# A change to a kernel

A Trainium2 kernel in raw Bass. Each change is traced through the code before it is run; then its result is given, and at the end why.

## The inputs

From the reference program:

~~~python
D_MODEL = 1024
BATCH = 1
SEQ = 1024
DEPTH = 2
RG_WIDTH = D_MODEL // 2
RG_BLOCKS = 8
RG_BLOCK = RG_WIDTH // RG_BLOCKS
CONV_WIDTH = 4
RG_C = 8.0
GLA_HEADS = 4
GLA_VDIM = D_MODEL // 2
GLA_KDIM = GLA_VDIM // 2
GLA_HK = GLA_KDIM // GLA_HEADS
GLA_HV = GLA_VDIM // GLA_HEADS
GLA_LOWRANK = 16
GLA_GATE_TAU = 16.0
GLA_CHUNK = 64
EVEN_IN = 2 * RG_WIDTH + 2 * GLA_KDIM + 2 * GLA_VDIM + GLA_LOWRANK
MIX_WIDTH = RG_WIDTH + GLA_VDIM
FOX_HEADS = 16
FOX_HD = D_MODEL // FOX_HEADS
FOX_BLOCK = 128
ODD_IN = 4 * D_MODEL + FOX_HEADS
D_FF = 4 * D_MODEL
N_EVEN = (DEPTH + 1) // 2
N_ODD = DEPTH // 2
ALPHA = (2 * DEPTH) ** 0.25
BETA = (8 * DEPTH) ** -0.25
LN_EPS = 1e-5
RMS_EPS = 1e-6
DEPTH_2 = 1
D_MIX = D_MODEL
D_A = D_MIX // 2
D_B = D_MIX - D_A
HEADS_A = 4
HEAD_DIM_A = D_A // HEADS_A
HEADS_B = 8
CHUNK = 128
CONV_B_WIDTH = 31
D_FF_2 = 2816
CONV_F_WIDTH = 3
D_IN = 2 * D_A + 2 * D_B
DEEPNORM_ALPHA = (2.0 * DEPTH_2) ** 0.25
_first_inputs = second_inputs
def setup_inputs(seed=0):
    out = dict(first_inputs(seed))
    for name, value in second_inputs(seed + 1).items():
        if name != "x":
            out[name + "_2"] = value
    return out
def setup_inputs(seed=0):
    import zlib
    import numpy as np
    out = dict(_drawn_inputs(seed))
    spreads = {}
    factors = {'ev_conv_b': 2.803,
     'ev_rg_ba': 44.453,
     'ev_rg_bx': 31.743,
     'ev_gla_w_up': 2.748,
     'ev_gla_b_up': 8.0,
     'ev_gla_norm_g': 6.141,
     'od_b_f': 32.28,
     'od_q_norm_g': 8.0,
     'od_k_norm_g': 8.0,
     'mlp_b1': 3.722,
     'mlp_b2': 2.675,
     'ln1_g_2': 2.69}
    for name, (base, spread) in spreads.items():
        noise = np.random.default_rng([zlib.crc32(name.encode()), seed]).standard_normal(out[name].shape)
        drawn = base * np.exp(spread * noise) if base else spread * noise
        out[name] = __import__('jax').numpy.asarray(drawn.astype(out[name].dtype))
    for name, factor in factors.items():
        out[name] = (out[name] * factor).astype(out[name].dtype)
    return out
~~~

## The kernel

This version passes the check below. Parts that the changes do not touch are left out, as marked.

~~~python
from contextlib import ExitStack, contextmanager
import numpy as np
import concourse.bass as bass
from concourse import mybir
F32 = mybir.dt.float32
F32R = mybir.dt.float32r
ALU = mybir.AluOpType
ACT = mybir.ActivationFunctionType
P = 128
D = 1024
SEQ = 1024
HALF = 512
# ... lines 13 to 24 left out
NA, ND = 2, 4
CONV_B = 31
CONV_PAD = CONV_B - 1
class Tally:
# ... lines 29 to 32 left out
    def leave(self, count):
        assert self.j == self.per, (self.sem, self.j, self.per)
        self.n += count * self.per
        self.it, self.j = None, 0
    def wait_at(self, k):
        v = self.n + self.j + k
        if self.it is None:
            if v > 0:
                self.eng.wait_ge(self.sem, v)
        elif self.per == 0:
            if v > 0:
                self.eng.wait_ge(self.sem, v)
        else:
            assert v > 0, (self.sem, v)
            self.eng.wait_ge(self.sem, self.it * self.per + v)
# ... lines 48 to 89 left out
        self.after = {}
# ... lines 91 to 164 left out
FF_SLOT = {"p1": (0, 0), "p2": (0, 1), "p6": (1, 0), "p5": (3, 0), "p7": (2, 0), "p3": (2, 1), "p4": (3, 1)}
FF_ORDER = ("p1", "p2", "p6", "p5", "p7", "p3", "p4")
# ... lines 167 to 246 left out
PAST = {
    "fp_mm": ("od_w", 242), "fp_lo": ("od_wa", 114), "fp_hi": ("od_hi", 32), "fp_c": ("od_p", 128),
# ... lines 249 to 255 left out
    "f0_conv": ("z_ready", 2), "f0_silu": ("gla_sum", 8), "f0_f": ("od_pta", 128), "fy_free": ("fc_ready", 1),
# ... lines 257 to 291 left out
def build(nc, A, out):
    ctx = ExitStack()
    with ctx:
        base = 16512
        end = nc.sbuf_usable_end
        def at(name, shape, offset, dt=F32):
            size = int(np.prod(shape[1:])) * 4
            assert offset + size <= end, (name, offset + size, end)
# ... lines 300 to 349 left out
        def past(name, count):
            return S(name), (PAST[name][1] if name in PAST else 0) + count
# ... lines 352 to 359 left out
        assert n_ptile * P <= PV_W and n_prow <= 656
# ... lines 361 to 363 left out
        def vec(name, w=NK):
            if name not in vcol:
                vcol[name] = (sum(x for _, x in vcol.values()), w)
                assert vcol[name][0] + w <= 29 * NK
# ... lines 368 to 477 left out
            plan.add("sp", 1, tiles, len(SP_ITEMS))
# ... lines 479 to 613 left out
        def _(pe):
            w_ready = Tally(pe, S("w_ready"))
            a_free, d_free = Tally(pe, S("a_free")), Tally(pe, S("d_free"))
            ada_sum = Tally(pe, S("ada_sum"))
            done = S("gemm_done")
            turn = {"a": 0, "d": 0}
            def a_bank():
                b = turn["a"] % NA
                turn["a"] += 1
                a_free.take()
                return b
            def d_bank():
                b = NA + turn["d"] % ND
                turn["d"] += 1
# ... lines 628 to 739 left out
            def seven_products(last_up):
# ... lines 741 to 772 left out
                with rounds(pe, ROUNDS_S - 1, (w1, 2), (a_free, 4), (d_free, 28), (wc, 7), (hc, 7)):
# ... lines 774 to 777 left out
            def mlp(l):
# ... lines 779 to 831 left out
                if l == 0:
                    pe.wait_ge(S("t_free"), T_AT["u", 1, 1, 7] + 1)
                    with rounds(pe, 6, (w_ready, 8), (a_free, 8), (d_free, 16), (h_ready, 8), (ada_sum, 2)) as it:
# ... lines 835 to 866 left out
            def even():
# ... lines 868 to 930 left out
                for p in range(2):
                    if p == 0:
                        pe.wait_ge(S("wup_in"), 16)
                        a_free.wait_at(NA)
# ... lines 935 to 1003 left out
                    a_free.wait_at(NA)
# ... lines 1005 to 1205 left out
            def spatial(fresh):
# ... lines 1207 to 1210 left out
                def sp_d_bank():
# ... lines 1212 to 1214 left out
                    return NA + (turn_d[0] - 1) % 2
                def t_conv(h, *ts):
                    if h:
                        a_free.wait_at(NA)
# ... lines 1219 to 1313 left out
                        t_conv(1, 0, 1, 2, 3)
                w = []
                for h in range(2):
                    pe.wait_ge(S("ys_ready"), 4 + 4 * h)
                    for mh in range(2):
                        if h == 0:
                            w.append((tile(), tile()))
                        for t in range(4):
                            row_item(UL, h, t, w[mh], mh)
                            i = 4 * mh + t
                            if h and i >= 2:
                                t_u(5, 0, *((i - 2,) if i < 6 else (2 * i - 8, 2 * i - 7)))
            def ffn(fresh):
                ph = PH["ffn"]
                slots = [(WH[t[2]], WL[t[2]]) for t in ph["tiles"]]
                lo, hi = slice(0, HALF), slice(HALF, SEQ)
                moving = {"p1": (UH, UL, 0, lo), "p2": (UH, UL, 4, lo), "p4": (UH, UL, 4, hi), "p3": (UH, UL, 0, hi),
                          "p6": (US2H, US2L, 0, lo), "p5": (US1H, US1L, 0, lo), "p7": (US3H, US3L, 0, lo)}
                made = {"p6": "s2_lo", "p5": "s1_lo", "p7": "s3_lo", "p3": "s4_lo"}
                def up(h, m, fresh=None, turned={}):
                    if h == 0:
                        w_ready.take()
                    u_item(slots[m], h, fresh=fresh, between=lambda k: t_u(5, 1, *turned.get(k, ())))
                def product(r, name, b, start):
                    pe.wait_ge(*past("fp_lo", 7 * r + FF_NTH[name]))
                    xh, xl, k0, c = moving[name]
                    wh, wl = FPH[name], FPL[name]
                    for k in range(4):
                        if r == 0 and name in made:
                            pe.wait_ge(*past(made[name], k + 1))
                        w = slice(k * P, (k + 1) * P)
                        pe.matmul(bank(b), wh[:, w], xh[:, k0 + k, c], start=start and k == 0, stop=False, skip_group_check=True)
                        pe.matmul(bank(b), wh[:, w], xl[:, k0 + k, c], start=False, stop=False, skip_group_check=True)
                        mm = pe.matmul(bank(b), wl[:, w], xh[:, k0 + k, c], start=False, stop=(k == 3), skip_group_check=True)
                    mm.then_inc(S("fp_mm"), 1)
                def round_(r):
                    b = r % 2
                    if r >= 2:
                        pe.wait_ge(*past("fp_c", 4 * (r - 1)))
                    product(r, "p1", b, True)
                    if r:
                        pe.wait_ge(*past("fp_d", 3 * (r - 1) + 1))
                    product(r, "p2", 6, True)
                    pe.wait_ge(*past("fp_c", 4 * r + 1))
                    product(r, "p6", b, False)
                    if r:
                        pe.wait_ge(*past("fp_d", 3 * r))
                    product(r, "p5", 7, True)
                    pe.wait_ge(*past("fp_c", 4 * r + 2))
                    product(r, "p7", b, False)
                    pe.wait_ge(*past("fp_c", 4 * r + 3))
                    product(r, "p3", 7, False)
                    pe.wait_ge(*past("fp_d", 3 * r + 2))
                    product(r, "p4", b, False)
                def down(j, h, order):
                    s = j % 2
                    for i, (tb, mh) in enumerate(order):
                        n = 16 * j + 8 * h + i
                        if n < 8:
                            name, count = FD_ENTRY[n]
                            pe.wait_ge(*past(name, count))
                        else:
                            pe.wait_ge(*past("fd_add", n - 7))
                        o = bank(FD_BANK[n % 8])
                        x = slice(tb * P, (tb + 1) * P)
                        wh, wl = WDH[s][mh], WDL[s][mh]
                        pe.wait_ge(*past("fd_w", 2 * j + 2 if h or order != BY_COLUMN[0] else 2 * j + mh + 1))
                        for k in range(2):
                            if i == 0:
                                pe.wait_ge(*past("fd_lo", 4 * j + 2 * h + k + 1))
                            c = slice(k * HALF, (k + 1) * HALF)
                            pe.matmul(o, FSH[s][:, k, x], wh[:, c], start=(k == 0), stop=False)
                            pe.matmul(o, FSL[s][:, k, x], wh[:, c], start=False, stop=False)
                            mm = pe.matmul(o, FSH[s][:, k, x], wl[:, c], start=False, stop=(k == 1))
                        mm.then_inc(S("fd_mm"), 1)
                up(0, 0, fresh)
                up(0, 1)
                t_u(5, 1, 0, 1)
                up(0, 2, None, {2: (2,), 5: (3,)})
                up(0, 3, None, {2: (4,), 5: (5,)})
# ... lines 1394 to 1401 stand in the diff
                    for h in range(2):
                        down(j, h, (BY_BLOCK if last else BY_COLUMN)[h])
            even()
            mlp(0)
            odd(2)
            mlp(1)
            spatial(4)
            ffn(5)
        @block.scalar
        def _(act):
            gd = Tally(act, S("gemm_done"))
            chain = Chain(act, S("act_chain"))
            mine = Tally(act, S("a_free"), NA)
            turn = [0]
            half = lambda h: slice(h * HALF, (h + 1) * HALF)
            col = lambda t, j: t[:, j:j + 1]
            def a_bank():
                gd.take()
                turn[0] += 1
                return bank((turn[0] - 1) % NA)
            def settle():
                act.sem_inc(S("turns"), 1)
            def free(ins):
                ins.then_inc(S("a_free"), 1)
                mine.skip()
            ada_step = Tally(act, S("ada_step"), 6 * NK)
            ada_row = lambda l, j, k, n: A["ada_w"][l, j].rearrange("(k p) m -> p k m", p=P)[:, k:k + n, :]
            def block_stds(h):
                act.wait_ge(S("nv"), nv_done[0] + 1)
                nv_done[0] += 1
                act.activation(RS[:, 4 * h:4 * h + 4], MV8[:, 4 * h:4 * h + 4, 1], ACT.Sqrt, bias=EPSL[:, :])\
                    .then_inc(S("ns"), 1)
            nv_done = [0]
            def squares(t, waste, sem, count):
                act.wait_ge(S(sem), count)
                chain.done(act.activation(waste, X[:, t, :], ACT.Square, bias=MV8[:, t, 0:1], scale=-1.0,
                                          accum_out=MV8[:, t, 1:2]))
            def root(out, squared):
                act.activation(out, squared, ACT.Sqrt, bias=EPSL[:, :], scale=1.0 / D).then_inc(S("ns"), 1)
            def share_norm(n):
                act.wait_ge(S("nmr"), SHARED_NORMS.index(n) + 1)
                for t in (2, 3):
                    act.activation(X[:, t, :], X[:, t, :], ACT.Identity, bias=NMX[:, t:t + 1],
                                   scale=RS[:, t:t + 1]).then_inc(S("xa"), 1)
            def t_take(key):
                act.wait_ge(S("t_done"), T_AT[key] + 1)
                return bank(T_BANK[T_AT[key]])
            def t_u(n, h, *ks):
                ug, ub = (MOD[:, 0, 8:16], MOD[:, 0, 0:8]) if n == 0 else norm_vec(n)
                for k in ks:
                    b = t_take(("u", n, h, k))
                    act.activation(UH[:, k, half(h)], b, ACT.Identity, bias=col(ub, k), scale=col(ug, k))
                    if n == 5 and (h == 0 or k < 4):
                        raw = RS1[:, k, :] if h else RS2[:, k, :] if k < 4 else RS4[:, k - 4, :]
                        act.activation(raw, b, ACT.Identity, bias=col(ub, k), scale=col(ug, k)).then_inc(S("t_free"), 1)
                        continue
                    act.activation(b, b, ACT.Identity, bias=col(ub, k), scale=col(ug, k)).then_inc(S("t_free"), 1)
            def t_rows(n, *js):
                for j in js:
                    b = t_take(("x", n, j))
                    act.activation((XG, XB)[j // 2][n][:, half(j % 2)], b, ACT.Copy).then_inc(S("t_free"), 1)
            def t_gate(g):
                for j in range(2):
                    b = t_take(("g", g, j))
                    act.activation(GROW[:, half(j)], b, ACT.Copy).then_inc(S("t_free"), 1)
            act.sem_inc(S("a_free"), NA)
            ev_wa, ev_wx = A["ev_rg_wa"][0], A["ev_rg_wx"][0]
            def gate_blocks(c):
                for w, t in ((ev_wa, WGA), (ev_wx, WGX)):
                    for i in range(2):
                        act.dma_start(t[64 * i:64 * i + 64, 64 * i:64 * i + 64],
                                      w[bass.ds(2 * c + i, 1), :, :].rearrange("a p n -> (a p) n"))\
                            .then_inc(S("wg_in"), 16)
            act.wait_ge(S("prow_zero"), 1)
            rest = []
            for n, ap in prow.items():
                at_row = 0
                while at_row < ap.shape[0]:
                    r = pcol[n] + at_row
                    k = min(ap.shape[0] - at_row, P - r % P)
# ... lines 1482 to 1505 left out
            def even():
                go = Tally(act, S("gla_o"))
                def ev_bank(key):
                    gd.wait_at(EV_AT[key] + 1)
                    turn[0] += 1
                    return bank((turn[0] - 1) % NA)
# ... lines 1512 to 1665 left out
            def seven_products():
# ... lines 1667 to 1671 left out
                def relu(q, b1):
                    up.take()
                    settle()
                    turn[0] += 1
                    r = HR[q][:, :]
                    free(act.activation(r, bank((turn[0] - 1) % NA), ACT.Relu, bias=b1))
# ... lines 1678 to 1965 left out
            def spatial():
                block_stds(1)
                def sp_bank(key):
                    gd.wait_at(SP_AT[key] + 1)
                    turn[0] += 1
                    return bank((turn[0] - 1) % NA)
# ... lines 1972 to 2085 left out
            def ffn():
# ... lines 2087 to 2089 left out
                def first_item(h, m):
                    act.wait_ge(S("gemm_done"), item0 + 4 * h + m + 1)
                    b = bank(turn[0] % NA)
                    turn[0] += 1
                    c = m if m < 2 else 20 + m
                    if h:
                        act.wait_ge(*past("f0_conv", 4))
# ... lines 2097 to 2102 left out
                                         scale=taps("conv_f_w_2", c, 2))
                    free(ins)
                def first_silu(h, m):
                    act.wait_ge(*past("f0_conv", 4 * h + m + 1))
                    if h:
                        act.wait_ge(*past(f"f_sent{m}", 16))
                    act.activation(FO[m][:, :], bank(2 + m), ACT.Silu).then_inc(S("f0_silu"), 1)
                def s_hi(n, k):
                    sem, count = {3: ("s3_raw", k + 1), 2: ("s2_raw", k + 1), 4: ("s4_raw", k + 1), 1: ("s4_lo", k + 1)}[n]
                    act.wait_ge(*past(sem, count))
                    if n == 4:
                        act.wait_ge(S("gemm_done"), item0 + 8)
                    out = UH[:, k, HALF:SEQ] if n == 4 else {3: US3H, 2: US2H, 1: US1H}[n][:, k, :]
                    raw = {3: RS3, 2: RS2, 4: RS4, 1: RS1}[n][:, k, :]
                    act.activation(out, raw, ACT.Copy).then_inc(S(f"s{n}_hi"), 1)
                src = {"p1": RAW[0][:, 0:HALF], "p2": RAW[0][:, HALF:D], "p3": RAW[1][:, HALF:D], "p6": FT2[:, :],
                       "p5": FT1[:, :], "p7": FPR["p7"][:, :], "p4": FPR["p4"][:, :]}
                def w_hi(r, name):
                    if r == 0:
                        act.wait_ge(S("gemm_done"), item0 + 5 + FF_SLOT[name][0])
                    else:
                        act.wait_ge(*past("fp_mm", 7 * (r - 1) + FF_NTH[name]))
                    sem, count = {"p1": ("f_ra", 16 * (r + 1)), "p2": ("f_ra", 16 * (r + 1)), "p3": ("f_rb", 16 * (r + 1)),
                                  "p6": ("ft2", r + 1), "p5": ("ft1", r + 1), "p7": ("ft3", r + 1), "p4": ("ft4", r + 1)}[name]
                    act.wait_ge(*past(sem, count))
                    act.activation(FPH[name][:, :], src[name], ACT.Copy).then_inc(S("fp_hi"), 1)
                def copy(r, nth, out, b):
                    act.wait_ge(*past("fp_mm", 7 * r + nth))
                    act.activation(out, bank(b), ACT.Copy).then_inc(S("fp_c"), 1)
                def tap_2(r, m, z, b):
                    c = r + FF_PLAIN + 22 * m
                    act.activation(bank(b), z, ACT.Identity, bias=taps("conv_f_b_2", c), scale=taps("conv_f_w_2", c, 2))\
                        .then_inc(S("fp_y"), 1)
                z = [ZZ[m, h][:, 2:2 + HALF] for m in range(2) for h in range(2)]
                def last_gate(r):
                    if r:
                        act.wait_ge(*past("fp_cv", 4 * r))
                    copy(r, 7, z[1], r % 2)
                    act.wait_ge(*past("fp_c", 4 * r + 4))
                    if r:
                        act.wait_ge(*past("fp_s", 2 * r))
                    tap_2(r, 0, z[1], 3)
                def silu(r, h):
                    act.wait_ge(*past("fp_cv", 4 * r + (4 if h else 1)))
                    act.wait_ge(*past(f"f_sent{h}", 16 * (2 + r)))
                    act.activation(FO[h][:, :], bank(2 + h), ACT.Silu).then_inc(S("fp_s"), 1)
                def f_hi(j):
                    act.wait_ge(*past("f_raw", 16 * (j + 1)))
                    if j == 1:
                        act.wait_ge(*past("fp_mm", 7 * _R + 6))
                    elif j >= 2:
                        act.wait_ge(*past("fd_mm", 16 * (j - 1)))
                    else:
                        act.wait_ge(*past("fp_mm", 7 * _R + 4))
                    for h in range(2):
                        for k in range(2):
                            act.activation(FSH[j % 2][:, k, half(h)], FRAW[:, k, half(h)], ACT.Copy).then_inc(S("fd_hi"), 1)
                act.wait_ge(*past("fy_free", 1))
                first_item(0, 0)
                t_u(5, 1, 0, 1)
                first_item(0, 1)
                t_u(5, 1, 2, 3, 4, 5)
                first_item(0, 2)
                t_u(5, 1, 6, 7)
                first_item(0, 3)
                first_silu(0, 0)
                first_silu(0, 1)
                for k in range(4):
                    s_hi(3, k)
                first_item(1, 0)
                w_hi(0, "p1")
                w_hi(0, "p2")
                for k in range(4):
                    s_hi(2, k)
                first_item(1, 1)
                w_hi(0, "p6")
                first_item(1, 2)
                first_silu(1, 0)
                first_item(1, 3)
                w_hi(0, "p5")
# ... lines 2183 to 2189 stand in the diff
                for r in range(FF_ROUNDS):
# ... lines 2191 to 2215 stand in the diff
                    if nxt:
                        w_hi(r + 1, "p5")
                        w_hi(r + 1, "p7")
                        w_hi(r + 1, "p3")
                    act.wait_ge(*past("fp_d", 3 * r + 3))
                    if r:
                        act.wait_ge(*past("fp_f", 2 * r))
                    tap_2(r, 1, z[2], 4)
                    tap_2(r, 1, z[3], 5)
                f_hi(0)
                last_gate(_R)
                silu(_R, 1)
                for j in range(1, FF_DOWN):
                    f_hi(j)
                def end_normed(t):
                    act.wait_ge(S("end_r"), t + 1)
                    act.activation(X[:, t, :], X[:, t, :], ACT.Identity, bias=NMX[:, t:t + 1],
                                   scale=RS[:, t:t + 1]).then_inc(S("end_x"), 1)
                for t in range(NT):
                    squares(t, WASTE[:, :], "end_mean", t + 1)
                    root(RS[:, t:t + 1], MV8[:, t:t + 1, 1])
                    if 1 <= t <= END_POOL:
                        end_normed(t - 1)
            even()
            mlp(0)
            odd()
            mlp(1)
            spatial()
            ffn()
        @block.vector
        def _(dve):
            gd = Tally(dve, S("gemm_done"))
            ns = Tally(dve, S("ns"))
            af = Tally(dve, S("a_free"), NA)
            mine = Tally(dve, S("d_free"), ND)
            chain = Chain(dve, S("dve_chain"))
            ada_in, ada_step = [Tally(dve, S(f"ada_in{i}")) for i in range(3)], Tally(dve, S("ada_step"))
            turn = [0]
            half = lambda h: slice(h * HALF, (h + 1) * HALF)
            def d_bank():
                gd.take()
                turn[0] += 1
                return bank(NA + (turn[0] - 1) % ND)
            def free(ins):
                ins.then_inc(S("d_free"), 1)
                mine.skip()
            def ada_add(out, w, k, signal=None):
                c = CS[:, k:k + 1]
                if k == 0:
                    ins = dve.tensor_scalar(out, w, c, None, ALU.mult)
                else:
                    ins = dve.scalar_tensor_tensor(out=out, in0=w, scalar=c, in1=out, op0=ALU.mult, op1=ALU.add)
                ins.then_inc(S("ada_step"), 1)
                ada_step.take()
                if k == NK - 1:
                    dve.sem_inc(S("ada_sum"), 1)
            def add_x(order, between=None):
                for i, (tb, mh) in enumerate(order):
                    b = d_bank()
                    x = X[:, tb, half(mh)]
                    free(dve.tensor_tensor(x, b, x, ALU.add))
                    if between is not None:
                        between(i)
            def stats(*tbs, each=False):
                mine.wait_at(0)
                for tb in tbs:
                    for e in range(2):
                        ins = dve.bn_stats(BST8[:, tb, 6 * e:6 * e + 6], X[:, tb, half(e)])
                chain.done(ins)
                for tb in tbs:
                    ins = dve.bn_aggr(MV8[:, tb, :], BST8[:, tb, :])
                    if each or tb % 4 == 3:
                        ins.then_inc(S("nv"), 1)
            def added(tb, mh, b):
                x = X[:, tb, half(mh)]
                return dve.tensor_tensor_reduce(out=x, in0=b, in1=x, scale=1.0, scalar=0.0, op0=ALU.add, op1=ALU.add,
                                                accum_out=BST8[:, tb, mh:mh + 1])
            def mean(tb, sem, count, signal):
                dve.wait_ge(S(sem), count)
                dve.tensor_scalar(MV8[:, tb, 0:1], BST8[:, tb, 0:1], BST8[:, tb, 1:2], 1.0 / D, ALU.add, ALU.mult)\
# ... lines 2296 to 2421 left out
            def even():
# ... lines 2423 to 2465 left out
                def ev_bank(key):
                    gd.wait_at(EV_AT[key] + 1)
                    turn[0] += 1
                    return bank(NA + (turn[0] - 1) % ND)
# ... lines 2470 to 2646 left out
            def seven_products():
# ... lines 2648 to 2672 left out
                def products(after):
                    for i in range(28):
                        prod.take()
                        turn[0] += 1
                        x = into[i // 4][:, i % 4, :]
                        free(dve.tensor_tensor(x, bank(NA + (turn[0] - 1) % ND), x, ALU.add))
# ... lines 2679 to 2956 left out
            def spatial():
                taps, turn_d = [0], [0]
                def sp_bank(key):
                    gd.wait_at(SP_AT[key] + 1)
                    turn_d[0] += 1
                    return bank(NA + (turn_d[0] - 1) % 2)
# ... lines 2963 to 3111 left out
            def ffn():
# ... lines 3113 to 3117 left out
                def first_conv(h, m):
# ... lines 3119 to 3125 left out
                    if h:
                        ins.then_inc(S("f0_conv"), 1)
                        return
                    fch.done(ins)
                    dve.tensor_copy(FZ[:, m, 0:2], FZ[:, m, HALF:HALF + 2]).then_inc(S("f0_conv"), 1)
                    dve.wait_ge(*past("f0_conv", 4 * h + m + 1))
                def first_f(h, m):
                    dve.wait_ge(*past("f0_silu", 2 * h + m + 1))
                    dve.wait_ge(*past("f0_conv", 4 * h + m + 3))
# ... lines 3135 to 3150 left out
                def t1_t2(r):
# ... lines 3152 to 3155 left out
                    else:
                        dve.wait_ge(*past("fp_lo", 7 * (r - 1) + 4))
# ... lines 3158 to 3276 left out
                        gated(r - 1, 1)
                    conv(r, 0, 0, 1, 1)
                    if r + 1 < FF_ROUNDS:
                        t1_t2(r + 1)
                    if 2 <= r < 2 + FF_RES // 2:
                        residual(2 * r - 4)
                        residual(2 * r - 3)
                    sum_(r, 5, 1, 1, r % 2, 3)
                    if r + 1 < FF_ROUNDS:
                        t3(r + 1)
                    sum_(r, 6, 1, 0, 7, 2)
                    if r == _R:
                        f_lo(0, 0, 0)
                        f_lo(0, 0, 1)
                    conv(r, 1, 0, 2, 2)
                    conv(r, 1, 1, 3, 3)
                    gated(r, 0)
                f_lo(0, 1, 0)
                f_lo(0, 1, 1)
                conv(_R, 0, 1, 4, 4)
                gated(_R, 1)
                dve.wait_ge(*past("x5", FF_RES))
                for j in range(FF_DOWN - 1):
                    for h in range(2):
                        for i, (tb, mh) in enumerate(BY_COLUMN[h]):
                            x = X[:, tb, half(mh)]
                            fd_free(dve.tensor_tensor(x, fd_bank(), x, ALU.add))
                            if h and i % 2:
                                f_lo(j + 1, i // 4, i // 2 % 2)
                for i in range(8):
                    end_add(0, i)
                    if i in (2, 4, 6):
                        end_mean(i // 2 - 1, 1)
                    elif i == 5:
                        inverse(0)
                    elif i == 7:
                        inverse(1)
                        end_mean(3, 0)
                for i in range(8):
                    end_add(1, i)
                    if i == 0:
                        inverse(2)
                    elif i in (2, 4, 6):
                        end_mean(i // 2 + 3, 1)
                        if i == 2:
                            inverse(3)
                    elif i == 3:
                        dve.wait_ge(S("row6_in"), 32)
                        final(3)
                    elif i == 5:
                        inverse(4)
                end_mean(7, 0)
                final(4)
                for t in range(5, NT):
                    inverse(t)
                    final(t)
            even()
            mlp(0)
            odd()
            mlp(1)
            spatial()
            ffn()
        @block.sync
        def _(sp):
            xin = A["x"].rearrange("a (t p) d -> p (a t) d", p=P)
            ada = A["ada_w"][0, 0].rearrange("(k p) m -> p k m", p=P)
            def first_columns(g):
                for k in range(NK):
                    src = ada[:, k, 0:2 * D].rearrange("p (a b c) -> p a b c", a=2, b=2)[:, :, g, :]
                    sp.dma_start(ADS[g][k // 4][:, k % 4, :].rearrange("p (a c) -> p a c", a=2), src)\
                        .then_inc(S(f"ada0_in{g}{ada_tile(k)[0]}"), 16)
            def ffn_loads():
                sent = [0, 0]
                def raw_b(r):
                    if r == 0:
                        sp.wait_ge(S("w_ready"), PH["ffn"]["W"] + 4)
                    else:
                        sp.wait_ge(*past("fp_lo", 7 * (r - 1) + 6))
                    sp.dma_start(view3(RAW[1], NK), cols(w_up, (r + FF_PLAIN) * P + D_FF2)).then_inc(S("f_rb"), 16)
                def raw_a(r):
# ... lines 3357 to 3362 stand in the diff
                    sp.wait_ge(*past(sem, count))
                    sp.dma_start(ffd[n * P:(n + 1) * P, h * HALF:(h + 1) * HALF], FO[i][:, :]).then_inc(S(f"f_sent{i}"), 16)
                    sent[i] += 16
                def residual_rows(q):
                    if q:
                        sp.wait_ge(*past("x5", 4 * q))
                    for dst, name in ((LG, "ln1_g_2"), (LB, "ln1_b_2")):
                        sp.dma_start(dst[:, :], A[name][q * 256:(q + 1) * 256].unsqueeze(0).broadcast_to([P, 256]))\
                            .then_inc(S("row5_in"), 16)
                def gated_rows(j):
                    if j == 0:
                        sp.wait_ge(*past("fp_mm", 7 * _R + 2))
                    else:
                        sp.wait_ge(*past("fd_lo", 4 * j))
                    sp.wait_ge(*past("f_sent0", 16 * (2 * j + 2)))
                    sp.wait_ge(*past("f_sent1", 16 * (2 * j + 2)))
                    sp.dma_start(FRAW[:, :, :], ffd[2 * j * P:2 * (j + 1) * P, :].rearrange("(k p) t -> p k t", p=P))\
                        .then_inc(S("f_raw"), 16)
                def down_tile(j, t):
                    if j == 0:
                        sp.wait_ge(*(past("ft4", FF_ROUNDS) if t == 0 else past("fp_lo", 7 * _R + 6)))
                    else:
                        sp.wait_ge(*past("fd_w", 2 * (j - 1) + t + 1))
                    sp.dma_start(view3(RAW[t], 2), rows2(w_down, 2 * j, 2, t * HALF, HALF)).then_inc(S(f"wd_raw{t}"), 16)
                raw_a(0)
                raw_b(0)
                residual_rows(0)
# ... lines 3390 to 3397 stand in the diff
                        raw_b(r + 1)
                        raw_a(r + 1)
                    send(0, r + 1, 0, "fp_f", 2 * r - 1)
                    send(1, r + 1, 1, "fp_f", 2 * r)
                    if r in (4, 6, 8):
                        residual_rows(r // 2 - 1)
                down_tile(0, 0)
                down_tile(0, 1)
                gated_rows(0)
                send(0, _R + 2, 0, "fp_f", 2 * _R + 1)
                send(1, _R + 2, 1, "fp_f", 2 * _R + 2)
                down_tile(1, 0)
                down_tile(1, 1)
                gated_rows(1)
                for j in range(2, FF_DOWN):
                    if j == FF_DOWN - 1:
                        sp.wait_ge(*past("f_sent0", sent[0]))
                        sp.wait_ge(*past("f_sent1", sent[1]))
                    for t in range(2):
                        down_tile(j, t)
                    gated_rows(j)
                sp.wait_ge(*past("x5", FF_RES))
            first_columns(0)
            sp.dma_start(X[:, 0:4, :], xin[:, 0:4, :]).then_inc(S("x_in0"), 16)
            small_loads = [(BF[:, :], A["od_b_f"].rearrange("a h -> h a"))]
            small_loads += [(QKG[64 * e:64 * e + 64, i:i + 1], A[n].rearrange("a h -> h a"))
                            for i, n in enumerate(("od_q_norm_g", "od_k_norm_g")) for e in range(2)]
            norm_loads = [(vec(v, 4)[:, c:c + 1], A[n][c:c + 1, :].rearrange("a h -> h a"))
                          for n, v in (("ln_a_g_2", "ag"), ("ln_a_b_2", "ab")) for c in range(4)]
            ready = S("w_ready")
            for ph in plan.order:
                T = len(ph["tiles"])
                if ph["items"] == 0:
                    for (src, _, slot, _), (name, v) in zip(ph["tiles"], ph["first"]):
                        sp.wait_ge(*past(name, v))
                        sp.sem_inc(S("turns"), 1)
                        for dst, ap in src(0, WR[slot]):
                            sp.dma_start(dst, ap).then_inc(S(f"raw_in{slot}"), 16)
                    continue
                if ph["raw_entry"] is not None:
                    sp.wait_ge(S(ph["raw_entry"][0]), ph["raw_entry"][1])
                def load(it, *js):
                    for j, (src, _, _, _) in enumerate(ph["tiles"]):
                        if js and j not in js:
                            continue
                        if j == 2 and ph["name"] == "even":
                            first_columns(1)
                            sp.dma_start(X[:, 4:8, :], xin[:, 4:8, :]).then_inc(S("x_in1"), 16)
                            for dst, a in small_loads:
                                sp.dma_start(dst, a).then_inc(S("bf_in"), 16)
                            for dst, a in norm_loads:
                                sp.dma_start(dst, a).then_inc(S("lna_in"), 16)
                            sp.dma_start(WUP[:, :], A["ev_gla_w_up"][0]).then_inc(S("wup_in"), 16)
                        v = ph["W"] + ph["raws"][j]
                        if it is not None:
                            assert v > 0
                            sp.wait_ge(ready, it * T + v)
                        elif v > 0:
                            sp.wait_ge(ready, v)
                        sp.sem_inc(S("turns"), 1)
                        for dst, ap in src(0 if it is None else it, RAW[j % NRAW]):
                            sp.dma_start(dst, ap).then_inc(S(f"land_in{j % NRAW}"), 16)
                def column_in(s, m, value):
                    sp.wait_ge(S("st_w1"), value)
                    sp.sem_inc(S("turns"), 1)
                    sp.dma_start(view3(RAW[m], NK), cols(w1s, s * 256 + (HALF + m * P))).then_inc(S(f"land_in{m}"), 16)
                def row_in(s, i, sem, value):
                    sp.wait_ge(*past(sem, value))
                    sp.sem_inc(S("turns"), 1)
                    sp.dma_start(view3(W2R[i], 1), w2s.rearrange("(k p) m -> p k m", p=P)[:, bass.ds(s * 2 + (4 + i), 1), :])\
                        .then_inc(S(f"w2_in{i}"), 16)
                if ph["name"] == "mlp1b":
                    pa = PH["mlp1a"]
                    sp.wait_ge(ready, pa["W"] + 8)
                    for m in range(2):
                        sp.dma_start(view3(RAW[m], NK), cols(w1s, HALF + m * P)).then_inc(S(f"land_in{m}"), 16)
                    for i in range(2):
                        row_in(0, i, "gemm_done", pa["I"] + 16)
                    column_in(1, 0, 1)
                    with sp.Fori(0, ROUNDS_S - 2) as s:
# ... lines 3478 to 3506 left out
        def _(pool):
# ... lines 3508 to 3543 left out
            hi = Tally(pool, S("w_hi"))
            def seven_products(split):
# ... lines 3546 to 3552 left out
                def column(m):
# ... lines 3554 to 3556 left out
                    pool.tensor_scalar(w[:, :], RAW[m][:, :], 1.0, 1.0, ALU.mult, ALU.mult).then_inc(S("w_hi"), 1)
# ... lines 3558 to 3620 left out
            def ffn_weights():
                src = {"p1": RAW[0][:, 0:HALF], "p2": RAW[0][:, HALF:D], "p3": RAW[1][:, HALF:D], "p6": FT2[:, :],
# ... lines 3623 to 3628 left out
                def w_lo(name):
                    hi_at[0] += 1
                    pool.wait_ge(*past("fp_hi", hi_at[0]))
                    subtract(FPL[name], src[name], FPH[name][:, :].bitcast(F32), "fp_lo")
# ... lines 3633 to 3658 left out
                w_lo("p1")
# ... lines 3660 to 3666 left out
                for r in range(FF_ROUNDS):
                    w_lo("p4")
                    if r + 1 < FF_ROUNDS:
                        for name in ("p1", "p2", "p6", "p5"):
# ... lines 3671 to 3676 left out
            for ph in plan.order:
                T = len(ph["tiles"])
                def split(it, after=0, js=range(99)):
                    for j, (src, _, slot, gate) in enumerate(ph["tiles"]):
# ... lines 3681 to 3712 left out
                        pool.tensor_scalar(WH[slot][:, 0:n], r[:, 0:n], 1.0, 1.0, ALU.mult, ALU.mult).then_inc(S("w_hi"), 1)
# ... lines 3714 to 3765 left out
~~~

## The check

Each version is built for the chip and then run in the instruction-level simulator with its race detector on. The run must end, and the outputs must be finite and agree with the reference within bounds. A version can fail by a data race, a semaphore race, a deadlock, NaN or inf, wrong values, a read of memory that it has not written, or a refusal by the build. The simulator fills memory that was never written with NaN and refuses most reads of bytes that still belong to an earlier tile. The race detector takes semaphore waits and drains, with what follows from them, as order. Queue order serves between TensorE's matmuls and transposes, except in the row-tile case below; on another engine it does not order a compute instruction's write after an earlier compute instruction's read, whatever the distance. It also counts as data races, when nothing orders them, two engines on one PSUM bank and 32-partition quadrant, reads included; two matmuls from different row tiles of one tiling mode into one bank and quadrant; and two Pool instructions in which different Q7 cores both read or both write the same 16 partitions, the cores being counted from each operand's start partition. A wait on an engine's compute instruction covers its earlier compute instructions. Most reads of SBUF or PSUM bytes last written under another tensor's name are refused, padding included.

## Change 1, to the kernel above

~~~diff
--- before.py
+++ after.py
@@ -1394,8 +1394,11 @@
                 t_u(5, 1, 6, 7)
                 for m in range(4):
                     up(1, m, fresh if m == 0 else None)
-                a_free.wait_at(NA)
+                assert turn["a"] % NA == 0
+                a_free.wait_at(NA - 1)
                 for r in range(FF_ROUNDS):
+                    if r == 1:
+                        a_free.wait_at(NA)
                     round_(r)
                 for j in range(FF_DOWN):
                     last = j == FF_DOWN - 1
@@ -2183,7 +2186,10 @@
                 for k in range(4):
                     s_hi(4, k)
                 first_silu(1, 1)
-                for k in range(4):
+                s_hi(1, 0)
+                act.wait_ge(*past("f0_conv", 8))
+                copy(0, 1, z[0], 0)
+                for k in range(1, 4):
                     s_hi(1, k)
                 w_hi(0, "p7")
                 w_hi(0, "p3")
@@ -2191,25 +2197,22 @@
                     if r:
                         last_gate(r - 1)
                         act.wait_ge(*past("fp_cv", 4 * r - 3))
-                    else:
-                        act.wait_ge(*past("f0_conv", 8))
-                    copy(r, 1, z[0], r % 2)
+                        copy(r, 1, z[0], r % 2)
                     w_hi(r, "p4")
                     if r:
                         silu(r - 1, 1)
                     nxt = r + 1 < FF_ROUNDS
-                    if nxt:
-                        w_hi(r + 1, "p1")
                     act.wait_ge(*past("fp_d", 3 * r + 1))
                     if r == 0:
                         act.wait_ge(*past("f0_f", 4))
                     else:
                         act.wait_ge(*past("fp_s", 2 * r - 1))
                     tap_2(r, 0, z[0], 2)
+                    copy(r, 3, z[2], r % 2)
                     if nxt:
+                        w_hi(r + 1, "p1")
                         w_hi(r + 1, "p2")
                     silu(r, 0)
-                    copy(r, 3, z[2], r % 2)
                     if nxt:
                         w_hi(r + 1, "p6")
                     copy(r, 4, z[3], 7)
@@ -3357,6 +3360,7 @@
                     if r == 0:
                         sp.wait_ge(S("w_ready"), PH["ffn"]["W"] + 3)
                     else:
+                        sp.wait_ge(*past("fp_lo", 7 * (r - 1) + 2))
                         sp.wait_ge(*past("ft4", r))
                     sp.dma_start(view3(RAW[0], NK), cols(w_up, (r + FF_PLAIN) * P)).then_inc(S("f_ra"), 16)
                 def send(i, n, h, sem, count):
@@ -3390,8 +3394,8 @@
                 send(0, 0, 0, "f0_f", 1)
                 send(1, 1, 0, "f0_f", 2)
                 send(0, 0, 1, "f0_f", 3)
+                raw_a(1)
                 raw_b(1)
-                raw_a(1)
                 send(1, 1, 1, "f0_f", 4)
                 for r in range(1, FF_ROUNDS):
                     if r + 1 < FF_ROUNDS:
~~~

### Trace

1. Hunks in order.
 - PE, before the rounds: an assert on `turn["a"]`, `a_free.wait_at(NA - 1)` in place of `NA`, and `wait_at(NA)` moved to r == 1. Banks 0, 1, 6, 7.
 - ACT, before the loop: `s_hi(1, 0)`, the wait `f0_conv` 8, then `copy(0, 1, z[0], 0)`, then `s_hi(1, 1..3)`.
 - ACT, in the loop: `copy(r, 1, ...)` only for r ≥ 1; `w_hi(r + 1, "p1")` moves below `tap_2`; `copy(r, 3, z[2], r % 2)` moves above `w_hi` and `silu(r, 0)`.
 - SP: `raw_a(r)`, r ≥ 1, also waits `fp_lo` 7(r-1)+2.
 - SP: `raw_a(1)` is issued before `raw_b(1)`.

2. What does `wait_at(NA - 1)` prove? With N takes, N = n + j. ACT begins with `act.sem_inc(S("a_free"), NA)` and adds one per `free`, so N + 2 means that every item is freed and N + 1 means that all but the last are. The frees shown for these items come from ACT alone, in order, so N + 1 is met by `first_item(1, 2)`. The assert says that the next bank would be 0, so the eight `up` items sat in 0,1,0,1,0,1,0,1: item (1,2) in bank 0, item (1,3) in bank 1. Round 0 writes `b` = 0, then 6 and 7. Bank 1 is first written by round 1, after the moved `wait_at(NA)`. No bank meets its reader there.

3. Does the weaker wait lose cover for banks 6 and 7? Product p2 of round 0 writes bank 6 and p5 bank 7 with no `fp_d` wait. Earlier ACT readers of transposed banks are `t_u(5, 1, 0..7)`, the last pair of which stands before `first_item(0, 3)`, hence before `first_item(1, 2)`. A wait on that instruction covers ACT's earlier ones. Between items (1,2) and (1,3) only `first_silu(1, 0)` touches PSUM, on bank 2. The h = 0 banks that ACT rewrites in place precede the matrices that all `up` items consume. The PSUM side closes on ACT's order.

4. Can the assert refuse the build? `ffn` itself takes eight items, an even number. The counts of the earlier phases are partly left out, so the parity before `ffn` cannot be formed here. The ACT and PE bank turns must agree anyway, and `round_` uses `r % 2`. Nothing printed shows an odd count.

5. Does the early `copy(0, 1, z[0], 0)` block? It waits `fp_mm` 1, that is product p1 of round 0. That product waits `fp_lo` 1, and Pool's `w_lo("p1")` waits `fp_hi` 1, given by `w_hi(0, "p1")` far earlier on ACT. PE reaches p1 after `first_item(1, 2)`, also earlier. The other wait, `f0_conv` 8, is `first_conv(1, 3)` on DVE, fed by `first_item(1, 3)`, again earlier on ACT. A cycle would need DVE, before `first_conv(1, 3)`, or Pool, before `w_lo("p1")`, to wait for `s1_hi` 2 or more, or for `fp_hi` 5 or 6. The DVE opening of `ffn` and Pool lines 3633 to 3658 are left out, so this stays open; no printed line makes such a cycle.

6. Are z[0]'s bytes free then? The old code had the same wait `f0_conv` 8 in front, and it moved along. Lost in front of the copy are `s_hi(1, 1..3)` with `s4_lo` 2 to 4, and `w_hi` of p7 and p3. Those guard `US1H` and `FPH`. Whether `ZZ` shares bytes with a buffer that only they released is in the left-out layout. The first DVE consumer follows `fp_c` 1, which `copy(0, 1)` still gives.

7. Do the counts of `fp_c` and `fp_hi` hold their meaning? Copies, r = 0: nth 1, 3, 4, then 7 in `last_gate(0)`, giving 1, 2, 3, 4; r = 1: 5, 6, 7, 8. PE waits 4r+1 before p6, 4r+2 before p7, 4r+3 before p3, unchanged. For `fp_hi` the order remains p4(r), p1(r+1), p2, p6, p5, p7, p3; Pool's loop takes `w_lo("p4")` and then p1, p2, p6, p5. No count shifts to another producer.

8. `copy(r, 3, z[2], r % 2)` earlier: is z[2] still read by DVE from round r-1? Its last reader is `conv(r, 1, 1, 3, 3)`, taken as the third `fp_cv` of its round, so 4r-1 is needed. For r ≥ 1, `silu(r - 1, 1)` stands above and waits `fp_cv` 4(r-1)+4 = 4r. At r = 1 that is 4 against the needed 3; at the last round 4·_R against 4·_R-1. ACT's own `tap_2(r-1, 1, z[2], 4)` increments `fp_y`, which that conv must follow, so it is finished too. For r = 0 the wait `f0_conv` 8 precedes.

9. Does that copy stall anything it now precedes? It needs `fp_mm` 7r+3, product p6. p6 waits `fp_c` 4r+1 (done), `fp_lo` 7r+3 from `w_hi(r, "p6")` in an earlier trip, and at r = 0 `s2_lo`, from `s_hi(2, k)` earlier. p2 before it waits `fp_d` 3(r-1)+1, an older round. None needs `w_hi(r + 1, "p1")` or `silu(r, 0)`. Bank r % 2 is safe: p7, its next writer, waits `fp_c` 4r+2, and DVE's `sum_(r, 5, ...)` on that bank serves p7.

10. Moved `w_hi(r + 1, "p1")`: its waits are `fp_mm` 7r+1 and `f_ra` 16(r+2). `tap_2` before it needs `fp_d` 3r+1, which rests on p2 of round r. No reverse edge. In the last round `nxt` is false and the copy and `silu` remain.

11. `raw_a(1)` before `raw_b(1)`: who still reads RAW[0]? `src` names p1 and p2 there. `fp_lo` 2 proves both lo subtractions, and through Pool's `fp_hi` wait both hi copies. Before, `raw_b(1)`'s wait on `fp_lo` 6 gave this by SP order, so the new wait replaces it. The difference tiles remain: `ft4` 1 covers whoever makes FT4, but the lines making FT1 to FT4 are left out. If FT4 builds on FT2 and FT2 on FT1, the earlier reads precede it; the printed lines show no later reader of RAW[0]. For r ≥ 2 the loop still issues `raw_b` first, so the old cover stands.

12. Can SP stall? `send(0, 0, 1, ...)` precedes both loads, giving `f_sent0` 32 for `silu(0, 0)`. `send(1, 1, 1, ...)` follows both, as before, and only `silu(0, 1)` waits on it, in ACT's trip r = 1, after `copy(1, 1)`. `copy(1, 1)` needs round 1's p1 weight, which needs `raw_a(1)`: its waits `fp_lo` 2 and `ft4` 1 belong to round 0 and do not wait for SP's later sends. No cycle.

13. Weighing. No certain fault was found. Possible ones, in the order met: the assert's parity, then a DVE or Pool order unseen that crosses the early `copy(0, 1)`, then `ZZ` sharing bytes, then an FT1 read of RAW[0]. The riskiest new access is product p1 of round 0 writing bank 0 while ACT may still read bank 1, closed by `a_free.wait_at(NA - 1)` with the assert, and for bank 1 by `a_free.wait_at(NA)` at r == 1. The forecast is that the version passes, a hang in the left-out orders being the main doubt.

Verdict before the run: it passes the check (chance of passing: 77 in 100).

### Result

The version passed the check. It also gave the right result on a Trainium2 chip.

## Why change 1 passed

A near version failed with a data race:

~~~text
RaceCondition: Single-core race (core 0)
WRITE(RAW0_100) without proper synchronization with prior op READ(RAW0_100) which is Pool instruction #1580, but this WRITE is only synchronized with Pool instructions through #1571. The current op is SDMA packets on HWDGE queue of SP (qSPDynamicHW) engines 0,1,2,3,4,5,6,7,8,9,10,11,12,13,14,15 (#269 on engine 0).
Prior Instruction I-29548 :  PL TensorTensor wait:S[od_hi]>=33 out=[dt.float32r@FPL_p1_148_set:[[512, 128], [1, 256]]] in=[dt.float32@RAW0_100_set:[[1024, 128], [1, 256]], dt.float32@FPH_p1_141_set:[[512, 128], [1, 256]]] op=AluOpType.subtract 
[cut]
~~~

From that version to this one:

~~~diff
--- before.py
+++ after.py
@@ -1395,6 +1395,9 @@
                 for m in range(4):
                     up(1, m, fresh if m == 0 else None)
-                a_free.wait_at(NA)
+                assert turn["a"] % NA == 0
+                a_free.wait_at(NA - 1)
                 for r in range(FF_ROUNDS):
+                    if r == 1:
+                        a_free.wait_at(NA)
                     round_(r)
                 for j in range(FF_DOWN):
@@ -3358,4 +3361,5 @@
                         sp.wait_ge(S("w_ready"), PH["ffn"]["W"] + 3)
                     else:
+                        sp.wait_ge(*past("fp_lo", 7 * (r - 1) + 2))
                         sp.wait_ge(*past("ft4", r))
                     sp.dma_start(view3(RAW[0], NK), cols(w_up, (r + FF_PLAIN) * P)).then_inc(S("f_ra"), 16)
~~~

The easiest place to break was `raw_a(1)`, which the change now issues before `raw_b(1)`. RAW[0] holds the p1 and p2 weights that Pool subtracts from. Previously `raw_b(1)` stood first on SP and waited `fp_lo` 7·0+6 = 6, so the reads were finished before `raw_a(1)` was issued.

With the order swapped, only `sp.wait_ge(*past("ft4", r))` would remain. The near version had just that. Its message names the pair: an SP DMA writing RAW0 against Pool #1580, a subtract into 256 of the 512 columns of FPL p1. That instruction waits `od_hi` ≥ 33, which is `fp_hi` 32+1, the round-0 p1 weight. The DMA was synchronised with Pool only through #1571.

The added line `sp.wait_ge(*past("fp_lo", 7 * (r - 1) + 2))` asks for `fp_lo` 2 at r = 1, after both the p1 and p2 subtractions. The deciding rule is that a DMA's write needs a wait reaching another engine's earlier compute read of the same bytes, here on the completion of the p2 subtraction, which covers Pool's earlier p1 reads. It is the checker's, and the message applies it.

The PSUM side holds by `assert turn["a"] % NA == 0`, `wait_at(NA - 1)` and `wait_at(NA)` at r == 1. The near version still had the stronger `a_free.wait_at(NA)` in front of all rounds, so its race does not come from there, and weakening that wait cannot have removed it; the weaker wait without the one at r == 1 is not run.

The trace in hindsight. The forecast was right. Step 11 decided it: it set the swapped loads against `fp_lo` 2 and named `raw_b(1)`'s old wait on `fp_lo` 6 as what had covered RAW[0]. Recounted, one sentence of step 3 is false: with n = 5, `t_u` takes the raw branch and its `continue` for every h = 0 bank and for k < 4, so ACT rewrites in place only the h = 1 banks of k = 4 to 7, not "the h = 0 banks". The conclusion stands, since those rewrites also precede `first_item(0, 3)` on ACT. In step 12, "only `silu(0, 1)` waits on it" overlooks `gated_rows(0)`, which also waits `f_sent1` 32, but on SP after the send, so nothing stalls. Step 13 named bank 0 as the riskiest access; the near version's run broke at RAW[0] instead, which the trace had closed.

Steps 4, 5, 6 and 11 rested on left-out lines: the parity of earlier items, DVE and Pool openings, the `ZZ` layout, and the makers of FT1 to FT4, where "If FT4 builds on FT2" was a guess. The pass settles these for the simulator: the assert held, nothing hung, and no race was reported on `ZZ` or RAW[0].

To carry over. When two loads on one queue swap places, list the waits that the later one inherited from the earlier, and check that each reader of the overwritten buffer is still reached by a remaining wait.
